# A change to a kernel

A Trainium2 kernel in Tile. Each change is traced through the code before it is run; then its result is given, and at the end why.

## The inputs

From the reference program:

~~~python
D_MODEL = 1024
BATCH = 1
SEQ = 2048
DEPTH = 2
N_MIXERS = 2
N_GLA = (DEPTH + 1) // N_MIXERS
N_RWKV = DEPTH // N_MIXERS
GLA_HEADS = 4
GLA_KEY_WIDTH = D_MODEL // 2
GLA_VAL_WIDTH = D_MODEL
GLA_DK = GLA_KEY_WIDTH // GLA_HEADS
GLA_DV = GLA_VAL_WIDTH // GLA_HEADS
GLA_GATE_RANK = 16
GLA_GATE_NORMALIZER = 16.0
GLA_CHUNK = 64
GLA_IN = 2 * GLA_KEY_WIDTH + 2 * GLA_VAL_WIDTH + GLA_GATE_RANK
RWKV_HEAD = 64
RWKV_WIDTH = D_MODEL
RWKV_HEADS = RWKV_WIDTH // RWKV_HEAD
RWKV_DECAY_RANK = 64
RWKV_ICLR_RANK = 64
RWKV_IN = 4 * RWKV_WIDTH + RWKV_DECAY_RANK + RWKV_ICLR_RANK
RMS_EPS = 1e-6
GN_EPS = 64e-5
kernel_name = "hybrid_gla_rwkv7_interleaved"
_first_inputs = setup_inputs
_narrow_inputs = setup_inputs
~~~

## The kernel

This version passes the check below. Parts that the changes do not touch are left out, as marked.

~~~python
import heapq
import math
from contextlib import ExitStack
from types import SimpleNamespace
import concourse.bass as bass
import concourse.tile as tile
from concourse import mybir
from concourse._compat import with_exitstack
F32 = mybir.dt.float32
F32R = mybir.dt.float32r
AF = mybir.ActivationFunctionType
ALU = mybir.AluOpType
PSUM = bass.MemoryType.PSUM
DRAM = bass.MemoryType.DRAM
P = 128
T = 2048
# ... lines 17 to 19 left out
NH = T // HALF
TB = 512
NTB = HALF // TB
C = 64
NC_ = TB // C
GH, GDK, GDV = 4, 128, 256
SC = 128
NS = TB // SC
# ... lines 28 to 32 left out
        "gla_post_norm", "rwkv_pre_norm", "rwkv_w_in", "rwkv_mu", "rwkv_w0", "rwkv_w_decay_up", "rwkv_a0",
        "rwkv_w_iclr_up", "rwkv_k_k", "rwkv_k_a", "rwkv_r_k", "rwkv_ln_w", "rwkv_ln_b", "rwkv_w_out",
        "rwkv_post_norm"]
_OUTS = [((1, T, D), "float32")]
def _places(*groups):
    res = {}
    for name, p in groups:
        res.update((f"{name}{j}", q) for j, q in enumerate(p)) if isinstance(p, tuple) else res.update({name: p})
    return res
class Trunk:
    def __init__(self, ctx, tc, ins, out):
        self.tc, self.nc, self.i, self.out = tc, tc.nc, ins, out
        self.sb = ctx.enter_context(tc.tile_pool(name="sb", bufs=1))
        self.pp = ctx.enter_context(tc.tile_pool(name="pp", bufs=1, space=PSUM))
        self.dr = ctx.enter_context(tc.tile_pool(name="dr", bufs=1, space=DRAM))
        self.n = 0
        self.last = {}
        self.clock, self.events = None, []
# ... lines 51 to 57 stand in the diff
        return self.sb.tile([P, *shape], dt, tag=tag, name=f"{tag}_{self.n}", bufs=self.BUFS[tag])
    def const(self, name, shape, dt=F32):
        return self.sb.tile(shape, dt, tag=name, name=name, bufs=1)
    def ps(self, tag, shape):
        self.n += 1
        return self.pp.tile(shape, F32, tag=tag, name=f"ps_{tag}_{self.n}", bufs=self.PB[tag])
    def put(self, name, fn, base=None):
        if self.clock is None:
            fn()
            return
        self.n += 1
        t = (self.clock if base is None else base) + self.PLACE[name]
        heapq.heappush(self.events, (t, self.n, fn))
    def run(self, until):
        while self.events and self.events[0][0] < until:
            self.clock, _, fn = heapq.heappop(self.events)
            fn()
        self.clock = until
    def mm(self, out, lhsT, rhs, start=True, stop=True):
        return self.nc.tensor.matmul(out, lhsT, rhs, start=start, stop=stop)
    def order(self, key, ins):
        prev = self.last.get(key)
        if prev is not None:
            self.tc.add_manual_dep(ins.ins, prev.ins.name,
                                   mybir.DependencyInfo(mybir.DependencyClass.NoSync, mybir.DependencyReason.DATA),
                                   reason="accumulation groups of one bank")
        self.last[key] = ins
    def mm3(self, out, lh, ll, rh, rl, nk, lsel, rsel, key=None, first=True, last=True):
        n = 3 * nk
        j = 0
        for k in range(nk):
            for a, b in ((lh, rh), (lh, rl), (ll, rh)):
                ins = self.mm(out, lsel(a, k), rsel(b, k), start=first and j == 0, stop=last and j == n - 1)
                if key is not None:
                    self.order(key, ins)
                j += 1
    def blocksum(self, out, hi, lo):
        self.mm(out, self.bo, hi, stop=False)
        self.mm(out, self.bo, lo, start=False)
    def split(self, src, hi, lo, quick=False):
        g = self.nc.gpsimd
        if not quick:
            g.tensor_scalar(hi, src, 1.0, 0.0, op0=ALU.mult, op1=ALU.add)
# ... lines 101 to 103 left out
        for c in (slice(0, n), slice(n, 2 * n)):
            self.nc.scalar.copy(hi[:, c], src[:, c])
            self.nc.vector.tensor_sub(lo[:, c], src[:, c], hi[:, c].bitcast(F32))
    def wfetch(self, src, a, b, quick=False, more=None, tags=("wh", "wl", None)):
# ... lines 108 to 111 left out
        st = self.t(tags[2] or ("ws", "Ti")[self.raws % 2], 1024)[:, :w]
        V = lambda t: t.rearrange("p (k c) -> p k c", k=a)
        nc.sync.dma_start(V(st)[:, :, 0:b], src.rearrange("(k p) c -> p k c", p=P))
        if more is not None:
            nc.sync.dma_start(V(st)[:, :, b:], more.rearrange("(k p) c -> p k c", p=P))
        def split():
            hi, lo = (self.t(t, 1024, dt=F32R)[:, :w] for t in tags[:2])
            if quick is not None:
                self.split(st, hi, lo, quick)
                return V(hi), V(lo)
            def part(c):
                c = slice(c * w // 3, (c + 1) * w // 3)
                nc.scalar.copy(hi[:, c], st[:, c])
                nc.gpsimd.tensor_sub(lo[:, c], st[:, c], hi[:, c].bitcast(F32))
            return V(hi), V(lo), [lambda c=c: part(c) for c in range(3)]
        return split
    def eighths(self, src, done, then):
# ... lines 129 to 131 left out
        def load(k):
            st = self.t("qs", TB)
            self.nc.sync.dma_start(st, src[k * P:(k + 1) * P, :])
            def high():
                self.nc.scalar.copy(hi[:, k, :], st)
                self.put("part.low", low)
            def low():
                self.nc.vector.tensor_sub(lo[:, k, :], st, hi[:, k, :].bitcast(F32))
                then()
            self.put("part.high", high)
        return [lambda k=k: load(k) for k in range(NK)]
    def setup(self, ahead=True):
        nc, i = self.nc, self.i
        g = nc.gpsimd
        if ahead:
            staged = [self.t("A", D) for _ in range(4)]
            gb = [self.t("bv", TB) for _ in range(2)]
# ... lines 149 to 153 left out
        ident = self.ident = self.const("ident", [P, P])
        g.memset(ident, 0.0)
        g.affine_select(out=ident, in_=ident, compare_op=ALU.not_equal, fill=1.0, base=0, pattern=[[-1, P]],
                        channel_multiplier=1)
        cc = self.cc = self.const("cc", [P, 6])
        for j, v in enumerate((1.0, 15 * math.log(2.0), GN_EPS, -0.5)):
            g.memset(cc[:, j:j + 1], v)
        self.one, self.c15, self.geps, self.nhalf = (cc[:, j:j + 1] for j in range(4))
# ... lines 162 to 165 left out
        self.ys = [[self.dr.tile([D, TB], F32, tag=f"ys_{l}_{q}", name=f"ys_{l}_{q}", bufs=1)
                    for q in range(NH * NTB)] for l in range(2)]
    def constants(self):
        nc, g, ident = self.nc, self.nc.gpsimd, self.ident
        mk = self.mask = self.const("mask", [P, P])
# ... lines 171 to 188 left out
        for h in (0, 64):
            g.tensor_scalar(cen[h:h + 64, h:h + 64], ident[h:h + 64, h:h + 64], 1.0, -1.0 / 64, op0=ALU.mult,
                            op1=ALU.add)
# ... lines 192 to 194 left out
        X = mybir.AxisListType.X
        nc.vector.tensor_reduce(m4q, ident.rearrange("p (q r c) -> p q r c", q=4, r=4), axis=X, op=ALU.add)
        nc.vector.tensor_reduce(m4, m4q.rearrange("p q r -> p r q"), axis=X, op=ALU.add)
        nc.vector.tensor_reduce(id32, ident.rearrange("p (q j) -> p j q", q=4), axis=X, op=ALU.add)
        m2 = self.m2 = self.const("m2", [P, 2])
        nc.vector.tensor_reduce(m2, m4.rearrange("p (u h) -> p u h", u=2), axis=X, op=ALU.add)
        mask16 = self.mask16 = self.const("mask16", [P, 32])
        g.memset(mask16[:, 16:32], 0.0)
        nc.vector.tensor_reduce(mask16[:, 0:1], id32[:, 16:32], axis=X, op=ALU.add)
        nc.vector.tensor_copy(mask16[:, 1:16], mask16[:, 0:1].broadcast_to([P, 15]))
# ... lines 205 to 207 left out
        self.Q = [self.t(t, GDV) for t in ("Tl", "TD", "TT", "wt")]
# ... lines 209 to 212 left out
    def params(self):
        nc, i = self.nc, self.i
        rows = self.t("L", 1024)
        vecs = [("mu", i["rwkv_mu"], 33), ("w0", i["rwkv_w0"], 8), ("a0", i["rwkv_a0"], 8), ("kk", i["rwkv_k_k"], 8),
                ("ka", i["rwkv_k_a"], 8), ("rk", i["rwkv_r_k"], 8), ("lw", i["rwkv_ln_w"], 8),
                ("lb", i["rwkv_ln_b"], 8), ("ba", i["gla_b_alpha"], 4), ("gh", i["gla_head_norm"], 2)]
        tot = sum(v[2] for v in vecs)
# ... lines 220 to 226 left out
        tp = self.ps("tp", [P, 512])
        nc.tensor.transpose(tp[:, 0:tot], rows[0:tot, 0:P], self.ident[0:tot, 0:tot])
        prm = self.const("prm", [P, tot])
        nc.vector.tensor_copy(prm, tp[:, 0:tot])
# ... lines 231 to 234 left out
        for dst, src, bias in (("omu", "mu", 1.0), ("nw0", "w0", 0.0), ("na0", "a0", 0.0), ("oka", "ka", 1.0)):
            nc.vector.tensor_scalar(self.v[dst], self.v[src], -1.0, bias, op0=ALU.mult, op1=ALU.add)
    def yrows(self, layer, half, j):
        q, c = divmod(8 * half + j, 4)
        return self.ys[layer][q][:, c * P:(c + 1) * P]
    def rstd(self, ss, n):
        nc = self.nc
        w = ss.shape[1]
        u = self.t("s1", 8)
        nc.vector.tensor_scalar(u[:, 0:w], ss, 1.0 / n, RMS_EPS, op0=ALU.mult, op1=ALU.add)
        r = self.t("s1", 8)
        nc.gpsimd.tensor_tensor(r[:, 0:w], u[:, 0:w], self.nhalf.broadcast_to([P, w]), op=ALU.pow)
        return r[:, 0:w]
    def norms(self, src, gb, done, staged=None):
# ... lines 249 to 253 left out
        if staged is None:
            pair = [self.t("A", D) for _ in range(2)]
        def square(j):
# ... lines 257 to 261 left out
            ss = self.t("s1", 8)
            ins = nc.scalar.activation(lo[:, :, j * P:(j + 1) * P], xt.rearrange("p (k c) -> p k c", k=NK), AF.Square,
                                       accum_out=ss[:, 0:1])
            if staged is None:
                self.order("start", ins)
            xts[j], rs[j] = xt, self.rstd(ss[:, 0:1], D)
        def scale(j):
            for kg in range(2):
                c2 = slice(kg * TB, (kg + 1) * TB)
                nc.vector.scalar_tensor_tensor(xts[j][:, c2], xts[j][:, c2], rs[j], gb[kg], op0=ALU.mult, op1=ALU.mult)
        def turn(j, kg):
            cols = slice(j * P, (j + 1) * P)
            tp = self.ps("tp", [P, 4, P])
            for k in range(4):
                nc.tensor.transpose(tp[:, k, :], xts[j][:, (kg * 4 + k) * P:(kg * 4 + k + 1) * P], self.ident)
            o = hi[:, kg * 4:kg * 4 + 4, cols]
            res = nc.scalar.copy(o, tp)
            nc.vector.tensor_sub(lo[:, kg * 4:kg * 4 + 4, cols], tp, o.bitcast(F32))
            return res
        return square, scale, turn
    def prenorm(self, src, gb, done):
        square, scale, turn = self.norms(src, gb, done)
        square(0)
        scale(0)
        for j in range(4):
            if j < 3:
                square(j + 1)
                scale(j + 1)
            for kg in range(2):
                yield self.PRE[0] + self.PRE[1] * (2 * j + kg)
                turn(j, kg)
    def acc(self, py, y, W):
        for k in range(NK):
            if k % 2 == 0:
                yield
            for m, (a, b) in enumerate(((0, 0), (0, 1), (1, 0))):
                self.mm(py, y[a][:, k, :], W[b][:, k, :], start=k == 0 and m == 0, stop=k == NK - 1 and m == 2)
    def outfirst(self, j, y, W):
        py = self.ps("pj", [P, TB])
        yield from self.acc(py, y, W)
        o = self.t(("kx", "rx")[j % 2], TB)
        self.nc.scalar.copy(o, py)
        self.nc.sync.dma_start(self.raw[j * P:(j + 1) * P, :], o)
    def outproj(self, take, W, g, res, dst, raw=None, g2=None, h2=None):
# ... lines 306 to 311 left out
        for ch, t in enumerate(gb2):
            nc.sync.dma_start(t, g2[0, c2(ch)].partition_broadcast(P))
        def finish(half, j, py, ss):
# ... lines 315 to 332 left out
            for ch in range(2):
                nc.vector.scalar_tensor_tensor(hs[ch], xt[ch], r, gb2[ch], op0=ALU.mult, op1=ALU.mult)
                tp = self.ps("ch", [P, 4, P])
# ... lines 336 to 344 left out
        for grp in groups:
            py = {}
# ... lines 347 to 362 left out
    def layer1out(self, x):
# ... lines 364 to 366 left out
        for ch in range(2):
            rh = self.t("R", NK, TB, dt=F32R)
            rl = self.t("R", NK, TB, dt=F32R)
            for k in range(NK):
                st = self.t(("kx", "rx")[k % 2], TB)
# ... lines 372 to 389 left out
        for _ in proj:
# ... lines 391 to 402 left out
        a(o, o, AF.Exp, scale=-1.0)
# ... lines 404 to 455 left out
    def load_alpha(self, h):
        us = self.t("us", 2, P)
        for r in (0, 16, 32):
            self.nc.sync.dma_start(us[r:r + 16, 0, :], self.i["gla_w_alpha_up"][0, :, h * P:(h + 1) * P])
        up = self.uh[0:48, 0, :]
# ... lines 461 to 463 left out
    def start(self, proj, norms, load, fetched, loaded):
        square, scale, turn = norms
# ... lines 466 to 514 left out
    def gla_proj(self, u, half, h, nxt, tbs, hT, take, ads, res):
# ... lines 516 to 528 left out
        def face(tb):
            tp = self.ps("tp", [P, NS, SC])
# ... lines 531 to 536 left out
            pz = self.ps("tp", [P, TB])
# ... lines 538 to 572 left out
        for tb, o in zip(tbs, res):
            v = o[2] = self.t("A", NS, GDV)
            pv = [self.ps(t, [P, w]) for t in ("ch", "ch", "pj", "pj")]
# ... lines 576 to 597 left out
        for which in self.feats(h, (2, 3, 4, 5)):
            W = take()
            for tb, o in zip(tbs, res):
# ... lines 601 to 607 left out
                else:
                    if u % 2 == 0:
                        if b == 0:
                            sg = self.t("ra", 2, TB)
# ... lines 612 to 617 left out
    def gla_rec(self, half, h, tb, span, q, k, v, sg, f):
        nc = self.nc
        at = lambda p: span[0] + span[1] * p
        Q = self.Q[h]
        yield at(self.REC[0])
        pt = self.ps("tp", [P, NS, SC])
# ... lines 624 to 635 left out
        pa = self.ps("tp", [P, NS, SC])
# ... lines 637 to 645 left out
        def pair(tag, x):
            t = self.t(tag, 2, GDV, dt=F32R)
            nc.scalar.copy(t[:, 0], x)
            (nc.vector if tag == "wa" else nc.gpsimd).tensor_sub(t[:, 1], x, t[:, 0].bitcast(F32))
            return t[:, 0], t[:, 1]
        def three(out, a, b, start, stop, key=None):
            for j, (x, y) in enumerate(((0, 0), (0, 1), (1, 0))):
                ins = self.mm(out, a[x], b[y], start=start and j == 0, stop=stop and j == 2)
                if key is not None:
                    self.order(key, ins)
        Qb = self.t("BK", 2, GDV)
        Qf = self.t("y", 2, GDV)
        Qn = Qb[:, 1, :]
        nc.gpsimd.tensor_scalar(Qn, Q, f[:, 4:5], 0.0, op0=ALU.mult, op1=ALU.add)
        og = [self.t("BK", 2, GDV) for _ in range(2)]
        ss = self.t("s1", 8)
        po = None
        Qhl, vhl = pair("wa", Qn), pair("qs", v[:, 0, :])
        for n in range(NS):
            yield at(self.REC[2] + self.REC[3] * n)
            if n % 2 == 0:
                po = self.ps(("y", "x")[n // 2], [P, 2, GDV])
            key = po.tensor.name
            pS = self.ps("tp", [P, GDV])
            three(pS, (kh[:, n, :], kl[:, n, :]), vhl, True, True)
            ab = [((atth[:, n, :], attl[:, n, :]), vhl), ((qh[:, n, :], ql[:, n, :]), Qhl)]
            for j, (a, b) in enumerate(reversed(ab) if n == 0 else ab):
                three(po[:, n % 2, :], a, b, j == 0, j == 1, key)
            if n < NS - 1:
                vhl = pair(("S", "qs")[n % 2], v[:, n + 1, :])
            nc.gpsimd.tensor_scalar(Qf[:, n % 2, :], Qn, f[:, n:n + 1], 0.0, op0=ALU.mult, op1=ALU.add)
            Qn = Q if n == NS - 1 else Qb[:, n % 2, :]
            nc.vector.scalar_tensor_tensor(Qn, pS, f[:, n:n + 1], Qf[:, n % 2, :], op0=ALU.mult, op1=ALU.add)
# ... lines 679 to 687 left out
        for b in range(2):
            yield at(self.REC[4] + self.REC[5] * b)
            pt = self.ps("tp", [P, NS, SC])
            for n in range(NS):
                nc.tensor.transpose(pt[:, n, :], og[n // 2][:, n % 2, b * P:(b + 1) * P], self.ident)
            oT = self.t(("sq", "BK")[b], TB)
            nc.vector.scalar_tensor_tensor(oT, pt.rearrange("p a b -> p (a b)"), self.v["gh"][:, b:b + 1], sg[b],
# ... lines 695 to 697 left out
    def shifted(self, name, pp, blk, o, then):
# ... lines 699 to 701 left out
        def last():
            nc.vector.scalar_tensor_tensor(o, pp, self.v["omu"][:, blk:blk + 1], ts[:, 0:TB], op0=ALU.mult, op1=ALU.add)
            if then is not None:
                then()
            self.put(name + ".carry", lambda: nc.gpsimd.tensor_scalar(cr, ts[:, TB:TB + 1], 1.0, 0.0, op0=ALU.mult,
                                                                      op1=ALU.add))
        def previous():
            nc.scalar.activation(ts[:, 1:TB + 1], pp, AF.Copy, scale=self.v["mu"][:, blk:blk + 1])
            self.put(name + ".sum", last)
        nc.gpsimd.tensor_scalar(ts[:, 0:1], cr, 1.0, 0.0, op0=ALU.mult, op1=ALU.add)
        self.put(name + ".mu", previous)
    def projw(self, name, hT, W, blk, o, then=None):
        pp = self.ps("pj", [P, TB])
        for k in range(NK):
            if k % 2 == 0:
                yield
            for m, (a, b) in enumerate(((0, 0), (0, 1), (1, 0))):
                self.mm(pp, W[a][:, k, :], hT[b][:, k, :], start=k == 0 and m == 0, stop=k == NK - 1 and m == 2)
        self.shifted(name, pp, blk, o, then)
    def lowrank(self, o, res):
        nc = self.nc
        H = (slice(0, 64), slice(64, 128))
        z = o[0:64, :]
        def tanh1():
            nc.scalar.activation(z, z, AF.Exp, scale=-2.0)
            self.put("tanh2", tanh2)
        def tanh2():
            nc.vector.tensor_scalar(z, z, 1.0, None, op0=ALU.add)
# ... lines 730 to 733 left out
        def tanh4():
            nc.vector.tensor_scalar(z, z, 2.0, -1.0, op0=ALU.mult, op1=ALU.add)
            self.put("high", high)
        def high():
            res.extend(self.t(t, TB, dt=F32R) for t in ("xw", "xa"))
            for h, x in zip(H, res):
                nc.scalar.copy(x[h], o[h])
            self.put("low", low)
        def low():
            for h, x in zip(H, res):
                nc.vector.tensor_sub(o[h], o[h], x[h].bitcast(F32))
            self.put("swap", swap)
        def swap():
            ps = self.ps("tp", [P, TB])
            for h in range(2):
                self.mm(ps[H[1 - h]], self.ident[H[h], H[h]], o[H[h]])
            self.put("face", lambda: face(ps))
        def face(ps):
            nc.scalar.copy(res[0][H[1]], ps[H[1]])
            nc.vector.tensor_copy(res[1][H[0]], ps[H[0]])
        self.put("tanh1", tanh1)
    def load_up(self, hp):
        i = self.i
        us = self.up = self.t("us", 2, P)
        for b, w in enumerate((i["rwkv_w_decay_up"], i["rwkv_w_iclr_up"])):
            for h in (0, 64):
                self.nc.sync.dma_start(us[h:h + 64, b, :], w[0, :, hp * P:(hp + 1) * P])
    def split_up(self, j):
        g, us = self.nc.gpsimd, self.up
        if j == 0:
            g.tensor_scalar(self.uh, us, 1.0, 0.0, op0=ALU.mult, op1=ALU.add)
            return
        for b in range(2):
            q = slice(64 * b, 64 * b + 64)
# ... lines 768 to 770 left out
    EARLY = 2
    SPAN = (0.6, 1, 1)
    END = (12, 12, 12, 12)
    def rwkv(self, g, out):
        nc, i = self.nc, self.i
        w, wo = i["rwkv_w_in"][0], i["rwkv_w_out"][0]
        off = dict(kx=8, rx=0, vx=16, sg=24, wa=32)
        steps = [(half, hp, tb) for half in range(NH) for tb in range(NTB) for hp in range(NHP)]
        N = len(steps)
        hT, W, tiles, parts = [], [], {}, []
        keys, blocks = [], []
        for n in range(-1, N + 1):
            m = n + 1
            if m < N:
                keys += [("wa", m)] * (m % NHP == 0) + [("kx", m), ("rx", m), ("vx", m)]
            if n >= N - 1:
                keys += [("out", j) for j in ((0, 1), (2, 3))[n - N + 1]]
            sg = n if n < self.EARLY else n - 1
            keys += [("sg", sg)] * (n >= 0 and (n == 0 or sg >= self.EARLY or n < self.EARLY))
# ... lines 790 to 798 left out
        def fetch():
            nxt.raw = None
            if blocks:
                src, a, b, quick = (*blocks.pop(0), False)[:4]
                st = self.t("ws", 1024)
                nc.sync.dma_start(st.rearrange("p (k c) -> p k c", k=a), src.rearrange("(k p) c -> p k c", p=P))
                nxt.raw = st, quick
        def split(name):
            if nxt.raw is None:
                return
            st, quick = nxt.raw
            pair = []
            ready.append(pair)
            def high():
                hi, lo = (self.t(t, 1024, dt=F32R) for t in ("wh", "wl"))
                pair.extend(x.rearrange("p (k c) -> p k c", k=NK) for x in (hi, lo))
                if quick:
                    self.split(st, hi, lo, True)
                    fetch()
                else:
                    nc.gpsimd.tensor_scalar(hi, st, 1.0, 0.0, op0=ALU.mult, op1=ALU.add)
                    self.put(name + ".low", lambda: low(hi, lo))
            def low(hi, lo):
                nc.gpsimd.tensor_sub(lo, st, hi.bitcast(F32))
                fetch()
            if quick:
                high()
            else:
                self.put(name + ".high", high)
        def more():
            if parts and len(blocks) < 25:
                self.put("part", parts.pop(0))
        def take(name="out"):
            split(name)
            if parts and len(blocks) >= 25 and len(blocks) % self.EVERY == 0:
                self.put("part", parts.pop(0))
            return ready.pop(0)
        def stream():
            for name, m in keys:
# ... lines 838 to 840 left out
                half, hp, tb = steps[m]
                blk = off[name] + (hp if name != "wa" else 0)
# ... lines 843 to 848 left out
                if name == "sg" and (m == 0 or hp == NHP - 1):
# ... lines 850 to 852 left out
                    else:
                        ch = q - NH * NTB
                        parts.extend(self.eighths(wo[:, ch * TB:(ch + 1) * TB], W, more))
# ... lines 856 to 859 left out
        for m, t in enumerate(self.first):
            k = slice(2 * m, 2 * m + 2)
            nc.scalar.copy(hi[:, k, :], t)
            (nc.gpsimd if m == 3 else nc.vector).tensor_sub(lo[:, k, :], t, hi[:, k, :].bitcast(F32))
        self.S = self.t("S", NHP, C)
        nc.gpsimd.memset(self.S, 0.0)
        self.ul = self.t("ul", 2, P, dt=F32R)
        for b in range(2):
            q = slice(64 - 64 * b, 128 - 64 * b)
            nc.gpsimd.tensor_scalar(self.ul[q, b, :], self.ident[q, :], 0.0, 0.0, op0=ALU.mult, op1=ALU.add)
        self.Ti = self.t("Ti", NC_, 2 * C)
        nc.gpsimd.memset(self.Ti, 0.0)
# ... lines 872 to 878 left out
        for _ in range(4 * 4 + 1):
            next(filler)
        self.clock = 0.0
        with self.tc.manual_schedule(engines={mybir.EngineType.PE, mybir.EngineType.DVE, mybir.EngineType.Activation,
                                              mybir.EngineType.Pool}):
            for n in range(N + 3):
                cnt = (12 if n == self.EARLY else 16) + self.MORE[n % NHP] * (n < N - NHP) if n + 1 < N else self.END[n + 1 - N]
                names = [f"f{c}" for c in range(16) if cnt > 12 or c % 4 != 3] + [f"e{c}" for c in range(cnt - 16)]
                for f in names:
                    self.put(f, lambda: next(filler, None), n)
                if n < N:
                    half, hp, tb = steps[n]
                    nx = steps[n + 1][1] if n + 1 < N else None, steps[n + 2][1] if n + 2 < N else None
                    self.step(n, half, hp, tb, tiles["x", n - hp], nx, tiles)
                self.run(n + 1)
            self.run(N + 9)
        self.clock = None
# ... lines 896 to 938 stand in the diff
    PRE = 0.2, 0.1
    def merge(self, *gens):
        act = [[next(g, None), j, g] for j, g in enumerate(gens)]
        while True:
            act = [a for a in act if a[0] is not None]
            if not act:
                return
            a = min(act, key=lambda a: (int(a[0] * self.SLOTS + 1e-6), a[1]))
            a[0] = next(a[2], None)
    def step(self, n, half, hp, tb, wa, nx, tiles):
        nc = self.nc
        act, dve, pool = nc.scalar, nc.vector, nc.gpsimd
        col = lambda name: self.v[name][:, hp:hp + 1]
        V3 = lambda a: a.rearrange("p (c t) -> p c t", c=NC_)
        f1 = lambda a: a.rearrange("p c t -> p (c t)")
        H = (slice(0, 64), slice(64, 128))
        hf = [slice(j * NC_ // 2, (j + 1) * NC_ // 2) for j in range(2)]
        put = lambda name, fn: self.put(name, fn, n)
        T = SimpleNamespace()
        def piece(fn):
            put(fn.__name__, fn)
        def pieces(count):
            return lambda fn: [put(f"{fn.__name__}{j}", lambda j=j: fn(j)) for j in range(count)]
        @piece
        def zero():
            T.s = self.t("s", NC_, C + 1)
            pool.memset(T.s[:, :, 0:1], 0.0)
            T.s1 = T.s[:, :, 1:C + 1]
        @piece
        def pw():
            T.pw = self.ps("tp", [P, TB])
            for u in (self.uh, self.ul):
                self.mm(T.pw, u[:, 0, :], wa[0], start=u is self.uh, stop=u is self.ul)
        @piece
        def s_exp():
            act.activation(T.s1, V3(T.pw), AF.Exp, scale=-1.0, bias=col("nw0"))
        @piece
        def s_ln():
            act.activation(T.s1, T.s1, AF.Ln, bias=self.one)
        @piece
        def s_inv():
            act.activation(T.s1, T.s1, AF.Exp, scale=-1.0)
        @piece
        def scan():
            T.ep = self.t("ce", NC_, C + 1)
            dve.tensor_tensor_scan(f1(T.ep), self.m520, f1(T.s), 0.0, op0=ALU.mult, op1=ALU.add)
        @piece
        def e_minus():
            T.em = V3(f1(T.s)[:, 0:TB])
            act.activation(T.em, T.ep[:, :, 1:C + 1], AF.Exp, scale=KAPPA)
        @piece
        def e_plus():
            act.activation(f1(T.ep), f1(T.ep), AF.Exp, scale=-KAPPA)
        @piece
        def ends():
            T.pc = self.t("cs", 8)
            pool.tensor_scalar(T.pc, T.ep[:, :, C], 1.0, 0.0, op0=ALU.mult, op1=ALU.add)
        @piece
        def pa():
            T.pa = self.ps("tp", [P, TB])
            for u in (self.uh, self.ul):
                self.mm(T.pa, u[:, 1, :], wa[1], start=u is self.uh, stop=u is self.ul)
# ... lines 1001 to 1006 left out
        def a_exp():
            T.a = self.t("a", TB)
            act.activation(T.a, T.pa, AF.Exp, scale=-1.0, bias=col("na0"))
        @piece
        def a_ln():
            act.activation(T.a, T.a, AF.Ln, bias=self.one)
        @piece
        def a_inv():
            act.activation(T.a, T.a, AF.Exp, scale=-1.0)
        @pieces(2)
        def ae(j):
            if j == 0:
                T.ae = [self.t(t, NC_ // 2, C) for t in ("TD", "TT")]
            pool.tensor_tensor(T.ae[j], V3(T.a)[:, hf[j]], T.em[:, hf[j]], op=ALU.mult)
        @piece
        def k_rate():
            pool.tensor_scalar(T.a, T.a, col("ka"), col("oka"), op0=ALU.mult, op1=ALU.add)
# ... lines 1024 to 1028 left out
        def kk():
            T.kk = self.t("kkx", TB)
            pool.tensor_scalar(T.kk, tiles["kx", n], col("kk"), 0.0, op0=ALU.mult, op1=ALU.add)
# ... lines 1032 to 1043 left out
        def pn():
            T.pn = self.ps("tp", [P, TB])
            self.blocksum(T.pn, T.hl[:, 0, :], T.hl[:, 1, :])
        @piece
        def n_ln():
            act.activation(T.sq, T.pn, AF.Ln, scale=2.0 ** 30)
        @piece
        def n_exp():
            act.activation(T.sq, T.sq, AF.Exp, scale=-0.5, bias=self.c15)
# ... lines 1053 to 1056 left out
        def bk_k():
            T.bk = self.t("bk", NC_, 3 * C)
            dve.tensor_mul(T.bk[:, :, C:2 * C], V3(T.k), T.em)
        @piece
        def ra_a():
            T.ra = self.t("ra", NC_, 2 * C)
            dve.tensor_mul(T.ra[:, :, 0:C], V3(T.kk), T.ep[:, :, 0:C])
        @pieces(2)
        def bk_b(j):
            dve.scalar_tensor_tensor(T.bk[:, hf[j], 0:C], V3(T.kk)[:, hf[j]], -1.0, T.ae[j], op0=ALU.mult, op1=ALU.mult)
        @piece
        def bk_copy():
            act.copy(T.bk[64:128, :, 2 * C:], T.bk[64:128, :, 0:C])
            T.lh = T.bk[H[0], :, 0:2 * C], T.bk[H[1], :, C:3 * C]
        @piece
        def ra_r():
            T.r = tiles["rx", n]
            pool.tensor_tensor(T.ra[:, :, C:], V3(T.r), T.ep[:, :, 1:C + 1], op=ALU.mult)
        @pieces(2)
        def pv(j):
            if j == 0:
                T.pv = self.ps("tp", [P, NC_ // 2, 2, C])
                T.v = tiles["vx", n]
            for j in (2 * j, 2 * j + 1):
                self.mm(T.pv[:, j], T.v[:, 2 * j * C:2 * (j + 1) * C], self.cen)
        @pieces(2)
        def ve(cg):
            if cg == 0:
                T.ve = [self.t("ve", 4, 2, C) for _ in range(2)]
            v = T.ve[cg]
            for e in range(2):
                for h in range(2):
                    act.copy(v[H[1 - h], e::2, h, :], T.pv[H[e], 2 * cg:2 * cg + 2, h, :])
# ... lines 1090 to 1092 left out
        @piece
        def r_high():
            T.rh = self.t("kkx", TB, dt=F32R)
            act.copy(T.rh, T.r)
        @piece
        def r_low():
            T.rl = self.t("s", TB, dt=F32R)
            dve.tensor_sub(T.rl, T.r, T.rh.bitcast(F32))
        @piece
        def pb():
            T.pb = self.ps("tp", [P, TB])
            self.blocksum(T.pb, T.rh, T.rl)
        @piece
        def bonus():
            T.bv = self.t("bv", TB)
            dve.tensor_mul(T.bv, T.pb, T.v)
        @pieces(4)
# ... lines 1110 to 1116 stand in the diff
                T.pA[cg] = [self.ps("tp", [P, 4, 2 * C]) for _ in range(2)]
            for c in (2 * j, 2 * j + 1):
                for h in range(2):
                    self.mm(T.pA[cg][h][:, c % 4, :], T.lh[h][:, c, :], T.ra[H[h], c, :])
# ... lines 1121 to 1127 stand in the diff
            if j == 0:
                T.AD = self.t("AD", 16, 2, NC_)
# ... lines 1130 to 1136 stand in the diff
                T.pB = [self.ps("tp", [P, NC_, C]) for _ in range(2)]
            for c in range(4 * j, 4 * j + 4):
                for h in range(2):
                    nc.tensor.transpose(T.pB[h][:, c, :], T.lh[h][:, c, :], self.ident[H[h], H[h]])
        @pieces(2)
        def tokens(h):
            if h == 0:
                T.BK = [self.t("BK", 4, 2, C) for _ in range(2)]
            for cg in range(2):
                act.copy(T.BK[cg][:, :, h, :], T.pB[h][:, cg * 4:cg * 4 + 4, :])
        @piece
        def lanes():
            L = self.t("L", 1024)
            T.L = L[:, 0:512].rearrange("p (t s) -> p t s", t=16)
            T.M = L[:, 512:768].rearrange("p (t s) -> p t s", t=16)
            T.E = L[:, 768:1024].rearrange("p (i m) -> p i m", i=32)
            dve.transpose(T.L, T.AD.rearrange("p t u c -> p (t u) c").unsqueeze(2).broadcast_to([P, 32, 2, NC_]))
        @pieces(2)
        def pick(u):
            if u == 0:
                dve.tensor_scalar(T.M, T.L[:, :, 0:16], self.m2[:, 0:1], None, op0=ALU.mult)
            else:
                dve.scalar_tensor_tensor(T.M, T.L[:, :, 16:32], self.m2[:, 1:2], T.M, op0=ALU.mult, op1=ALU.add)
        @pieces(28)
        def elim(j):
            s = 1 + j // 2
            m = 15 - s
            if j % 2 == 0:
                T.u = self.t("pp", 72)[:, 0:m * s].rearrange("p (t j) -> p t j", t=m)
                dve.tensor_mul(T.u, T.M[:, s + 1:16, s:s + 1].broadcast_to([P, m, s]),
                               T.M[:, s:s + 1, 0:s].broadcast_to([P, m, s]))
# ... lines 1168 to 1170 left out
        def unit_diag():
            pool.memset(T.M.rearrange("p t s -> p (t s)")[:, 0:256:17], 1.0)
        @pieces(4)
        def spread(j):
            half, u = divmod(j, 2)
            o, x, k = T.E[:, 16 * u:16 * u + 16, :], T.M[:, :, 8 * half:8 * half + 8], self.m4[:, 2 * u + half:2 * u + half + 1]
            if half == 0:
                dve.tensor_scalar(o, x, k, None, op0=ALU.mult)
            else:
                dve.scalar_tensor_tensor(o, x, k, o, op0=ALU.mult, op1=ALU.add)
        @piece
        def inv_t():
            T.TD = self.t("TD", NC_, 32)
            dve.transpose(T.TD.rearrange("p c (r m) -> p m r c", r=4), T.E.rearrange("p i m -> p m i"))
        @piece
        def inv_tt():
            T.TT = self.t("TT", NC_, 32)
            dve.transpose(f1(T.TT), f1(T.TD))
        @piece
        def pL():
            T.pL = self.ps("x", [P, NC_, 32])
            for c in range(NC_):
# ... lines 1193 to 1199 stand in the diff
            dve.tensor_mul(T.W, T.pL, self.mask16.unsqueeze(1).broadcast_to([P, NC_, 32]))
        @piece
        def pM():
            T.pM = self.ps("x", [P, NC_, 32])
            for c in range(NC_):
                for q in range(4):
                    q = slice(32 * q, 32 * q + 32)
                    self.mm(T.pM[q, c, :], T.TT[q, c, :], T.W[q, c, :])
        @piece
        def inv_add():
            dve.tensor_add(T.TD, T.pM, T.TD)
        @piece
        def inv_tt2():
            dve.transpose(f1(T.TT), f1(T.TD))
        @piece
        def pW():
            T.pW = self.ps("x", [P, NC_, 32])
# ... lines 1217 to 1223 stand in the diff
                T.wt = self.t("wt", NC_, 32)
            a1 = slice(64 * h + 32, 64 * h + 64)
            act.copy(T.wt[a1], T.pW[a1])
        @pieces(4)
        def Ti(q):
            b = slice(32 * q, 32 * q + 32)
            if q < 2:
                act.copy(self.Ti[b, :, b], T.TD[b])
            else:
                pool.tensor_scalar(self.Ti[b, :, b], T.TD[b], 1.0, 0.0, op0=ALU.mult, op1=ALU.add)
        @piece
        def pT():
            T.pT = self.ps("x", [P, NC_, 32])
            for c in range(NC_):
                for h in range(2):
                    a1 = slice(64 * h + 32, 64 * h + 64)
                    self.mm(T.pT[a1, c, :], T.TT[a1, c, :], T.wt[a1, c, :])
        @pieces(2)
        def Tl(h):
# ... lines 1243 to 1253 stand in the diff
                T.X0 = self.t("sq", 4, 2 * C)
            if j == 2:
# ... lines 1256 to 1262 stand in the diff
            if cg:
                T.pX1 = pX
            else:
                T.pX0 = pX
# ... lines 1267 to 1324 stand in the diff
            act.activation(T.y2, T.y, AF.Square)
        @piece
        def y_high():
            T.yh = self.t("sq", TB, dt=F32R)
            act.activation(T.yh, T.y, AF.Square)
        @piece
        def y_low():
            T.yl = self.t("a", TB, dt=F32R)
            dve.tensor_sub(T.yl, T.y2, T.yh.bitcast(F32))
        @piece
        def pg():
            T.pg = self.ps("ch", [P, TB])
            self.blocksum(T.pg, T.yh, T.yl)
        @piece
        def g_ln():
            act.activation(T.y2, T.pg, AF.Ln, scale=1.0 / C, bias=self.geps)
        @piece
        def g_exp():
            act.activation(T.y2, T.y2, AF.Exp, scale=-0.5)
        @piece
        def y_norm():
            pool.tensor_tensor(T.y, T.y, T.y2, op=ALU.mult)
        @piece
        def y_bonus():
            dve.scalar_tensor_tensor(T.y, T.y, col("lw"), T.bv, op0=ALU.mult, op1=ALU.add)
        @piece
        def sg_exp():
            T.g = tiles["sg", n]
            act.activation(T.y2, T.g, AF.Exp, scale=-1.0)
        @piece
        def sg_ln():
            act.activation(T.y2, T.y2, AF.Ln, bias=self.one)
        @piece
        def sg_inv():
            act.activation(T.y2, T.y2, AF.Exp, scale=-1.0)
        @piece
        def sg_mul():
            pool.tensor_tensor(T.g, T.g, T.y2, op=ALU.mult)
        @piece
        def y_gate():
            dve.scalar_tensor_tensor(T.g, T.y, col("lb"), T.g, op0=ALU.add, op1=ALU.mult)
            nc.sync.dma_start(self.ys[1][NTB * half + tb][hp * P:(hp + 1) * P, :], T.g)
# ... lines 1367 to 1391 left out
~~~

## The check

Each version is built for the chip and then run in the instruction-level simulator with its race detector on. The run must end, and the outputs must be finite and agree with the reference within bounds. A version can fail by a data race, a semaphore race, a deadlock, NaN or inf, wrong values, a read of memory that it has not written, or a refusal by the build. The simulator fills memory that was never written with NaN and refuses most reads of bytes that still belong to an earlier tile. Tile gives a tile its slot at its first write; tiles of one tag take their slots in the order in which the code first writes them, while other ready work may be reordered; a deadlock over slots is found when the kernel is built.

## Change 1, to the kernel above

~~~diff
--- before.py
+++ after.py
@@ -51,7 +51,7 @@
         self.raws = 0
     BUFS = dict(R=4, S=1, ul=1, ws=1, Ti=1, wh=2, wl=2, qs=1, A=5, ra=3, ve=5, BK=4, bk=1, kx=2, rx=2, vx=2, sg=2, bv=3, ts=1, s=1, ce=1,
                 a=1, kkx=1, sq=1, y=1, AD=1, L=1, Tl=1, TD=1, TT=1, pp=1, wt=1, wa=1, xw=1, xa=1, us=1,
-                st=4, cs=4, s1=8)
+                cs=4, s1=8)
     PB = dict(pj=2, tp=2, x=1, ch=2, y=1)
     def t(self, tag, *shape, dt=F32):
         self.n += 1
@@ -896,43 +896,44 @@
         for _ in filler:
             pass
     END = (12, 12, 12, 12)
-    PLACE = _places(
-        ("TX", (1.9642, 1.9856, 2.2823, 2.3628)), ("Ti", (1.7211, 1.8763, 1.6703, 1.9007)), ("Tl", (1.8994, 1.8838)),
-        ("X", (1.7106, 1.7241, 1.6413, 1.9238)), ("a_exp", 0.1197), ("a_inv", 0.1681), ("a_ln", 0.1216),
-        ("ae", (0.1924, 0.2177)), ("alpha", (1.8582, 1.9247, 2.3329, 2.1147)), ("bk_b", (0.4215, 0.4536)),
+    PLACE = _places( ("Ti", (1.7211, 1.8763, 1.6703, 1.9007)), ("Tl", (1.8994, 1.8838)),
+        ("X", (1.7106, 1.7241, 1.6413, 1.9238)), ("a_exp", 0.157), ("a_inv", 0.1681), ("a_ln", 0.158),
+        ("ae", (0.1924, 0.2177)), ("bk_b", (0.4215, 0.4536)),
         ("bk_copy", 0.4550), ("bk_k", 0.3998), ("bonus", 1.0840), ("diag", (0.6751, 0.7248, 0.7507, 0.7475)),
         ("e", (0.3702, 0.1433, 0.4119, 0.3762)), ("e_minus", 0.1244), ("e_plus", 0.2538),
         ("elim", (0.8700, 0.8890, 0.8899, 0.8950, 0.8963, 0.9509, 0.9536, 0.9633, 0.9637, 0.9830, 1.0073, 1.0099,
           1.0675, 1.0742, 1.1112, 1.1136, 1.1287, 1.1307, 1.1308, 1.1347, 1.1495, 1.1496, 1.1617, 1.1898, 1.1903,
           1.2292, 1.2729, 1.2730)),
-        ("ends", 0.4197), ("ev", (2.0257, 2.1421, 2.2822, 2.3566, 2.4895, 2.6762, 2.7407, 2.8442)),
+        ("ends", 0.4197),
         ("f", (0.1851, 0.0000, 0.1017, 0.6747, 0.3522, 0.8974, 0.4961, 0.4790, 0.6567, 0.3299, 0.4693, 0.2685,
           0.7641, 0.2393, 0.8354, 1.1372)),
-        ("face", 0.0152), ("g_exp", 3.6018), ("g_ln", 3.5776), ("high", 0.0429), ("inv_add", 1.6624),
+        ("face", 0.0152), ("g_exp", 2.63), ("g_ln", 2.62), ("high", 0.0429), ("inv_add", 1.6624),
         ("inv_t", 1.4268), ("inv_tt", 1.5042), ("inv_tt2", 1.7010), ("k_mul", 0.3125), ("k_rate", 0.2612),
         ("kk", 0.0000), ("kk_high", 0.2197), ("kk_low", 0.2613), ("kk_sq", 0.2037), ("kx.carry", 0.0000),
         ("kx.high", 0.0333), ("kx.low", 0.0090), ("kx.mu", 0.0000), ("kx.sum", 0.0925), ("lanes", 0.7937),
         ("low", 0.1144), ("low16", 1.4848), ("mask", (0.6106, 0.6639, 0.7474, 0.7436)), ("n_exp", 0.3252),
-        ("n_ln", 0.3236), ("next_state", (2.0869, 2.2337, 2.3229, 2.4517, 2.5656, 2.7072, 2.7806, 3.0673)),
+        ("n_ln", 0.3236),
         ("out.high", 0.0681), ("out.low", 0.0065), ("pA", (0.5597, 0.5762, 0.6998, 0.6999)), ("pB", (0.7726, 0.8133)),
-        ("pL", 1.4802), ("pM", 1.6082), ("pS", (2.0839, 2.1967, 2.3133, 2.4004, 2.5610, 2.6770, 2.7713, 2.8443)),
-        ("pT", 1.8743), ("pW", 1.7057), ("pX", (1.9072, 2.0258)), ("pa", 0.1004), ("part", 0.0158),
-        ("part.high", 0.1685), ("part.low", 0.0069), ("pb", 0.9748),
-        ("pe", (1.9641, 2.1317, 2.2414, 2.3499, 2.4894, 2.6092, 2.7138, 2.7895)), ("pg", 3.5349),
-        ("pick", (0.8325, 0.8476)), ("pn", 0.3124), ("pv", (0.1330, 0.2176)), ("pw", 0.0000), ("r_high", 0.5036),
+        ("pL", 1.4802), ("pM", 1.6082),
+        ("pT", 1.8743), ("pW", 1.7057), ("pX", (1.9072, 2.0258)), ("pa", 0.1550), ("part", 0.0158),
+        ("part.high", 0.1685), ("part.low", 0.0069), ("pb", 0.9748), ("pg", 2.6),
+        ("pick", (0.8325, 0.8476)), ("pn", 0.3124), ("pv", (0.94, 0.95)), ("pw", 0.0000), ("r_high", 0.5036),
         ("r_low", 0.7926), ("r_mul", 0.4681), ("ra_a", 0.4276), ("ra_r", 0.4661), ("rx.carry", 0.0791),
         ("rx.high", 0.0388), ("rx.low", 0.0414), ("rx.mu", 0.0264), ("rx.sum", 0.0900), ("s_exp", 0.0737),
         ("s_inv", 0.1069), ("s_ln", 0.1015), ("scan", 0.1217), ("sg.carry", 0.0037), ("sg.high", 0.0510),
-        ("sg.low", 0.0981), ("sg.mu", 0.1311), ("sg.sum", 0.0444), ("sg_exp", 3.7623), ("sg_inv", 3.7631),
-        ("sg_ln", 3.7630), ("sg_mul", 3.8291),
-        ("sp", (1.8477, 2.1139, 2.2822, 2.3505, 2.5049, 2.6862, 2.7138, 2.8313)),
+        ("sg.low", 0.0981), ("sg.mu", 0.1311), ("sg.sum", 0.0444), ("sg_exp", 2.68), ("sg_inv", 2.7),
+        ("sg_ln", 2.69), ("sg_mul", 2.72),
         ("spread", (1.2802, 1.2833, 1.4209, 1.2856)), ("state", 1.4350), ("swap", 0.3499), ("tanh1", 0.0548),
         ("tanh2", 0.1303), ("tanh3", 0.0000), ("tanh4", 0.0103), ("tokens", (0.8611, 0.9166)), ("unit", 0.4181),
-        ("unit_diag", 1.0995), ("up", (0.5939, 0.6638, 0.9101)), ("ve", (0.3293, 0.4031)), ("vx.carry", 0.0949),
+        ("unit_diag", 1.0995), ("up", (0.5939, 0.6638, 0.9101)), ("ve", (0.945, 0.97)), ("vx.carry", 0.0949),
         ("vx.high", 0.0035), ("vx.low", 0.1693), ("vx.mu", 0.0639), ("vx.sum", 0.0403), ("wa.carry", 0.0000),
         ("wa.high", 0.0479), ("wa.low", 0.0106), ("wa.mu", 0.0761), ("wa.sum", 0.0037), ("wt", (1.8476, 1.8477)),
-        ("y_bonus", 3.7435), ("y_copy", 3.0224), ("y_gate", 3.9107), ("y_high", 3.4326), ("y_low", 3.4564),
-        ("y_norm", 3.6978), ("y_sq", 3.4327), ("zero", 0.0000),
+        ("y_bonus", 2.67), ("y_copy", (2.40, 2.52)), ("y_gate", 2.75), ("y_high", 2.56), ("y_low", 2.58),
+        ("y_norm", 2.65), ("y_sq", 2.55), ("zero", 0.0000), ("Z", (2.03, 2.06)), ("alpha", (1.93, 1.94, 1.95, 1.96)),
+        ("eye", (1.935, 1.945, 1.955, 1.965)), ("turn", (2.0, 2.04)), ("turned", (2.02, 2.05)),
+        ("pG", (2.07, 2.08, 2.12, 2.13)), ("G", (2.09, 2.10, 2.14, 2.15)),
+        ("pS", (2.17, 2.21, 2.25, 2.29, 2.33, 2.37, 2.41, 2.45)), ("next_state", (2.18, 2.22, 2.26, 2.30, 2.34, 2.38, 2.42, 2.46)),
+        ("py", (2.36, 2.49)),
     )
     SLOTS = 16
     REC = 0.09, 0.15, 0.35, 0.13, 0.9, 0.05
@@ -1110,7 +1111,7 @@
         def pA(j):
             cg = j // 2
             if j == 0:
-                T.A = [self.t("A", 4, 2, 2 * C) for _ in range(2)]
+                T.A = [self.t("A", 4, 2, 2, C) for _ in range(2)]
             if j == 0:
                 T.pA = {}
             if j % 2 == 0:
@@ -1121,7 +1122,8 @@
         @pieces(4)
         def mask(j):
             cg, h = divmod(j, 2)
-            dve.tensor_mul(T.A[cg][:, :, h, :], T.pA[cg][h], self.mask.unsqueeze(1).broadcast_to([P, 4, 2 * C]))
+            V = lambda a: a.rearrange("p c (b t) -> p c b t", b=2)
+            dve.tensor_mul(T.A[cg][:, :, :, h, :], V(T.pA[cg][h]), V(self.mask.unsqueeze(1).broadcast_to([P, 4, 2 * C])))
         @pieces(4)
         def diag(j):
             cg, h = divmod(j, 2)
@@ -1130,7 +1132,7 @@
             for b in range(2):
                 q = slice(64 * h + 32 * b, 64 * h + 32 * b + 32)
                 act.copy(T.AD[q, :, :, cg * 4:cg * 4 + 4].rearrange("p t u c -> p c u t"),
-                         T.A[cg][q, :, h, 32 * b:32 * b + 32].rearrange("p c (u t) -> p c u t", u=2))
+                         T.A[cg][q, :, 0, h, 32 * b:32 * b + 32].rearrange("p c (u t) -> p c u t", u=2))
         @pieces(2)
         def pB(j):
             if j == 0:
@@ -1193,7 +1195,7 @@
                 for h in range(2):
                     for b in range(2):
                         q = slice(64 * h + 32 * b, 64 * h + 32 * b + 32)
-                        self.mm(T.pL[q, c, :], T.A[c // 4][q, c % 4, h, 32 * b:32 * b + 32], T.TD[q, c, :])
+                        self.mm(T.pL[q, c, :], T.A[c // 4][q, c % 4, 0, h, 32 * b:32 * b + 32], T.TD[q, c, :])
         @piece
         def low16():
             T.W = self.t("Tl", NC_, 32)
@@ -1217,7 +1219,7 @@
             for c in range(NC_):
                 for h in range(2):
                     a0, a1 = slice(64 * h, 64 * h + 32), slice(64 * h + 32, 64 * h + 64)
-                    self.mm(T.pW[a1, c, :], T.A[c // 4][a0, c % 4, h, 32:64], T.TD[a0, c, :])
+                    self.mm(T.pW[a1, c, :], T.A[c // 4][a0, c % 4, 0, h, 32:64], T.TD[a0, c, :])
         @pieces(2)
         def wt(h):
             if h == 0:
@@ -1243,11 +1245,6 @@
             a1 = slice(64 * h + 32, 64 * h + 64)
             act.copy(self.Ti[a1, :, 64 * h:64 * h + 32], T.pT[a1])
         @pieces(4)
-        def alpha(j):
-            cg, h = divmod(j, 2)
-            pool.tensor_scalar(T.A[cg][H[h], :, h, 0:C], T.ra[H[h], cg * 4:cg * 4 + 4, 0:C], 1.0, 0.0, op0=ALU.mult,
-                               op1=ALU.add)
-        @pieces(4)
         def X(j):
             cg, h = divmod(j, 2)
             if j == 0:
@@ -1256,7 +1253,7 @@
                 T.X1 = self.t("a", 4, 2 * C)
             X = T.X1 if cg else T.X0
             act.copy(X[H[h], :, 0:C], T.BK[cg][H[h], :, h, :])
-            act.copy(X[H[h], :, C:], T.A[cg][H[h], :, h, C:])
+            act.copy(X[H[h], :, C:], T.A[cg][H[h], :, 1, h, :])
         @pieces(2)
         def pX(cg):
             pX = self.ps("x", [P, 4, 2 * C])
@@ -1267,58 +1264,70 @@
             X = T.X1 if cg else T.X0
             for cc in range(4):
                 self.mm(pX[:, cc, :], self.Ti[:, 4 * cg + cc, :], X[:, cc, :])
+        @pieces(2)
+        def Z(cg):
+            T.Z[cg] = T.X1 if cg else T.X0
+            act.copy(T.Z[cg], T.pX1 if cg else T.pX0)
         @pieces(4)
-        def TX(j):
+        def alpha(j):
             cg, h = divmod(j, 2)
-            pX = T.pX1 if cg else T.pX0
-            act.copy(T.BK[cg][H[h], :, h, :], pX[H[h], :, 0:C])
-            act.copy(T.A[cg][H[h], :, h, C:], pX[H[h], :, C:])
-        T.S, T.sp, T.pe, T.pS = {0: self.S[:, hp, :]}, {}, {}, {}
+            pool.tensor_scalar(T.A[cg][H[h], :, :, h, :], T.ra[H[h], cg * 4:cg * 4 + 4, :].rearrange("p c (b t) -> p c b t", b=2), 1.0, 0.0, op0=ALU.mult, op1=ALU.add)
+        @pieces(4)
+        def eye(j):
+            cg, h = divmod(j, 2)
+            pool.tensor_scalar(T.BK[cg][H[h], :, h, :], self.ident[H[h], H[h]].unsqueeze(1).broadcast_to([64, 4, C]), 1.0,
+                               0.0, op0=ALU.mult, op1=ALU.add)
+        @pieces(2)
+        def turn(cg):
+            T.pt[cg] = self.ps("tp", [P, 4, 2, C])
+            for cc in range(4):
+                nc.tensor.transpose(T.pt[cg][:, cc], T.A[cg][:, cc, 0].rearrange("p h t -> p (h t)"), self.ident)
+        @pieces(2)
+        def turned(cg):
+            act.copy(T.A[cg][:, :, 0], T.pt[cg])
+        @pieces(4)
+        def pG(j):
+            cg = j // 2
+            if j % 2 == 0:
+                T.pG[cg] = [self.ps("tp", [P, 4, 2 * C]) for _ in range(2)]
+            for cc in (2 * (j % 2), 2 * (j % 2) + 1):
+                for h in range(2):
+                    self.mm(T.pG[cg][h][:, cc, :], T.A[cg][H[h], cc, 0].rearrange("p h t -> p (h t)"), T.Z[cg][H[h], cc, :])
+        @pieces(4)
+        def G(j):
+            cg, h = divmod(j, 2)
+            for o, x in ((T.BK[cg][:, :, h, :], slice(0, C)), (T.A[cg][:, :, 1, h, :], slice(C, 2 * C))):
+                dve.tensor_add(o, T.pG[cg][h][:, :, x], o)
+        T.Z, T.pt, T.pG, T.pS, T.py = {}, {}, {}, {}, {}
         @piece
         def state():
-            act.copy(T.ve[0][H[0], 0, 0, :], T.S[0][H[0]])
-            act.copy(T.ve[0][H[1], 0, 1, :], T.S[0][H[1]])
-        @pieces(NC_)
-        def sp(c):
-            T.sp[c] = self.t("st", C)
-            pool.tensor_scalar(T.sp[c], T.S[c], T.pc[:, c:c + 1], 0.0, op0=ALU.mult, op1=ALU.add)
-        @pieces(NC_)
-        def pe(c):
-            cg, cc = divmod(c, 4)
-            T.pe[c] = self.ps("ch", [P, C])
-            for h in range(2):
-                self.mm(T.pe[c][H[h]], T.A[cg][:, cc, h, 0:C], T.ve[cg][:, cc, h, :])
-        @pieces(NC_)
-        def ev(c):
-            cg, cc = divmod(c, 4)
-            act.copy(T.ve[cg][H[0], cc, 0, :], T.pe[c][H[0]])
-            act.copy(T.ve[cg][H[1], cc, 1, :], T.pe[c][H[1]])
+            act.copy(T.ve[0][H[0], 0, 0, :], self.S[H[0], hp, :])
+            act.copy(T.ve[0][H[1], 0, 1, :], self.S[H[1], hp, :])
         @pieces(NC_)
         def pS(c):
             cg, cc = divmod(c, 4)
-            T.pS[c] = self.ps("ch", [P, C])
-            for h in range(2):
-                self.mm(T.pS[c][H[h]], T.BK[cg][:, cc, h, :], T.ve[cg][:, cc, h, :])
-            if c == 0:
-                T.py = self.ps("y", [P, NC_, C])
-            key = T.py.tensor.name
-            for h in range(2):
-                self.order((key, h), self.mm(T.py[H[h], c, :], T.S[c][H[h]], T.ra[H[h], c, C:], stop=False))
-            for h in range(2):
-                self.order((key, h), self.mm(T.py[H[h], c, :], T.ve[cg][:, cc, h, :], T.A[cg][:, cc, h, C:], start=False))
+            T.pS[c] = self.ps("ch", [P, 2, C])
+            self.mm(T.pS[c], T.BK[cg][:, cc], T.ve[cg][:, cc])
         @pieces(NC_)
         def next_state(c):
-            p_c = T.pc[:, c:c + 1]
-            if c < NC_ - 1:
-                v = T.ve[(c + 1) // 4][:, (c + 1) % 4]
-                for h in range(2):
-                    dve.scalar_tensor_tensor(v[H[h], h, :], T.pS[c][H[h]], p_c[H[h]], T.sp[c][H[h]], op0=ALU.mult, op1=ALU.add)
-            T.S[c + 1] = self.t("st", C) if c < NC_ - 1 else self.S[:, hp, :]
-            dve.scalar_tensor_tensor(T.S[c + 1], T.pS[c], p_c, T.sp[c], op0=ALU.mult, op1=ALU.add)
-        @piece
-        def y_copy():
-            T.y = self.t("y", TB)
-            act.copy(T.y, f1(T.py))
+            for h in range(2):
+                o = T.ve[(c + 1) // 4][H[h], (c + 1) % 4, h, :] if c < NC_ - 1 else self.S[H[h], hp, :]
+                x, k = T.pS[c][H[h], h, :], T.pc[H[h], c:c + 1]
+                if h == 0:
+                    dve.tensor_scalar(o, x, k, None, op0=ALU.mult)
+                else:
+                    act.activation(o, x, AF.Copy, scale=k)
+        @pieces(2)
+        def py(cg):
+            T.py[cg] = self.ps("y", [P, 4, 2, C])
+            for cc in range(4):
+                self.mm(T.py[cg][:, cc], T.ve[cg][:, cc], T.A[cg][:, cc, 1])
+        @pieces(2)
+        def y_copy(cg):
+            if cg == 0:
+                T.y = self.t("y", TB)
+            for h in range(2):
+                act.copy(V3(T.y)[H[h], cg * 4:cg * 4 + 4], T.py[cg][H[h], :, h, :])
         @piece
         def y_sq():
             T.y2 = self.t("ce", TB)
~~~

### Trace

1. The diff, in order.
 - `BUFS` drops `st`.
 - `PLACE` drops `TX`, `sp`, `pe`, `ev`. It adds `Z`, `eye`, `turn`, `turned`, `pG`, `G`, `py`, and splits `y_copy`. It moves `pa`, `a_exp`, `a_ln`, `pv`, `ve`, `alpha`, `pS`, `next_state` and the y and sg tails.
 - `T.A` becomes `[4, 2, 2, C]`, ordered chunk, a/r block, head, column. `mask`, `diag`, `pL`, `pW`, `X` are reindexed.
 - `Z` copies pX back over X0/X1 (tags `sq`, `a`).
 - `alpha` writes both blocks; `eye` writes BK.
 - `turn`, `turned`, `pG`, `G` use PSUM tag `tp`.
 - `pS` (tag `ch`), `py` (tag `y`), `next_state` and `y_copy` are rewritten.

2. Layout. `T.lh` is (b,k) for head 0 and (k,b) for head 1, so rows `H[h]` of pA are b rows and the other half k rows. `V(T.pA[cg][h])` is [P,4,2,64], written to `T.A[cg][:, :, :, h, :]`, the same shape. Block 0 is a, block 1 is r. `diag`, `pL`, `pW` read block 0 with head h; `X` reads block 1. The old columns 0:C and C: map exactly. Every element is written by the four masks. `mask` has three free dimensions, within the ISA's 4-D pattern.

3. Does `alpha` or `eye` destroy something still needed? Last readers of b·a and b·r: `diag` 0.75, `pL` 1.4802, `pW` 1.7057, `X` up to 1.9238. `alpha` starts at 1.93 and `eye` at 1.935. X also reads BK rows `H[h]` before `eye`. All readers come first.

4. Algebra. After `alpha`, block 0 column group h holds alpha on rows `H[h]` and k·a on the other rows. `turn` transposes 128x128, giving rows (h,t). For h=1, columns 0:64 are k·a and 64:128 alpha. `pG` multiplies rows `H[h]` (64x128) by Z rows `H[h]` (64x128), giving 128x128 with alpha rows back on `H[h]`. `G` adds columns 0:C to BK (identity on `H[h]`, k on the rest) and C: to A block 1 (r on `H[h]`, k·r on the rest). So BK've is S plus the corrections plus k'v, and `next_state` scales it by `pc`. This equals the old pe/ev/pS chain with E substituted.

5. `pS` makes a [2C, 2C] product; the useful parts are `T.pS[c][H[h], h, :]`, as read. c=0 writes `ve[0][H[h],1,h]`; c=3 writes `ve[1][H[h],0,h]`; c=7 writes `self.S[H[h],hp]`. `state` seeds chunk 0 at 1.435, after `ve` at 0.97. `ve` fills only `H[1-h]`, so every row of each chunk is written before its `pS`. `py(0)` at 2.36 follows `next_state(2)` at 2.26; `py(1)` at 2.49 follows `next_state(6)` at 2.42. `y_copy` takes the diagonal blocks. Each matmul is a complete group with default start, so no open group loses its bits.

6. Operand legality. PSUM is read only by ACT and DVE; `alpha` and `eye` on Pool use SBUF. pG, pS and py outputs stay in one 2 KiB bank. `pS` and `py` pass a 3-D stationary operand such as `T.BK[cg][:, cc]`, contiguous over 128 elements. A 3-D output beside a 2-D operand already occurs in `pv`, but a 3-D stationary operand and a 3-D transpose output do not appear among the printed lines. The Trainium skill does not say whether the builder accepts these; the hardware pattern can express them.

7. Tag `x` has one slot. `pX(1)` at 2.0258 comes before `Z(0)` at 2.03, the last reader of pX0. Does that lock? PE waits for ACT's `Z(0)`, which needs only `pX(0)` and earlier ACT work (`turned(0)` 2.02, needing `turn(0)` at 2.0). Nothing there needs PE work after `pX(1)`. It is a stall, not a cycle.

8. Tag `tp` has two slots. Near a step boundary: pb (1.9748) is held until `bonus` of its step, at 2.084 relative to the older step. `turn(0)` 2.0 takes the slot freed by `ve(1)`. `pw` waits for `turned(0)`. `turn(1)` 2.04 then finds pb and pw live. pw is released by `s_exp` 2.0737, behind `turned(1)` 2.05 on ACT, so only `bonus` on DVE can free a slot. A cycle arises if a DVE piece before 0.084 waits on an ACT piece after 0.05.

9. Test that. `elim` at 0.0675 and 0.0742 needs only DVE/Pool data. The fourth key of an ordinary step completes at 0.0 (call 16): sg, with mu 0.1311 and sum 0.1755, harmless. vx ending at 0.8974 has its sum at 0.0016. `wa` ending at 0.0 would have mu 0.0761 and sum 0.0798, a cycle. With four extras in the step where `wa` is first key, it ends at 0.1851; its chain of about 0.798 then reaches `face` at 0.983, before `pw`. `MORE` is left out, but ending at 0.2393 would miss `pw`, so the e calls fit there. The `part.high`/`part.low` chain could fall inside the window (a start at 0.6747 gives 1.0502), but its actual start is in left-out lines. This stays a residual risk.

10. The rest of `tp`: `pG(0)` needs the slots of `turn(1)` and pw, freed by `turned(1)` and `s_exp`; `pG(2)` 2.12 follows G 2.09/2.10; `pa` 0.155 follows G 2.15; pv 0.94 follows tokens 0.9166; swap near 0.97 is freed by face before `turn(0)`. No cycle on the printed lines.

11. SBUF single slots. `a`: Z1 is read until `pG(3)` 2.13, next `a_exp` 2.157; yl 2.58 to pg 2.6, next X1 2.6413. `sq`: Z0 until 2.08, next kk_sq 2.2037; yh 2.56 to 2.6, next X0 2.7106. `ce`: ep last read 2.4661, y2 from 2.55 to 2.72. `y`: 2.40 to 2.75. The moved times fit these gaps. A, BK and ve peak at four of 5, 4 and 5.

12. Is `tiles["sg", n]` present at 2.68? Ordinary: sg n-1 ends at n+1.18, that is 2.18 relative. The last one: batch N ends N+0.8974, sum by N+1.07, needed at N+1.68. Present.

13. DVE and ACT halves of `next_state` read one bank in different quadrants (rows 0-63 and 64-127). The PSUM page lets different quadrants run together, and Tile orders same-bank pairs anyway.

14. Weighing: algebra, rows and lifetimes hold. The remaining doubts are a slot deadlock round `turn(1)` and a builder objection to the 3-D operands. The riskiest access is `turn(1)`'s write to `tp`, closed by `bonus` releasing pb on DVE. The forecast is a pass, with deadlock the likeliest failure.

Verdict before the run: it passes the check (chance of passing: 74 in 100).

### Result

The version passed the check.

## Why change 1 passed

A near version deadlocked:

~~~text
DeadlockException: Deadlock detected!
Tile qs_2435_10454 (needed by I-10455, InstDMACopy from kernel.py::134) is waiting for a slot of tag 'qs' of pool 'sb' (bufs=1); all of that tag's slots are held by qs_2367_10180.
Tile us_2474_10679 (needed by I-10680, InstDMACopy from kernel.py::760) is waiting for a slot of tag 'us' of pool 'sb' (bufs=1); all of that tag's slots are held by us_2166_10128.
Tile ws_2412_10343 (needed by I-10344, InstDMACopy from kernel.py::804) is waiting for a slot of tag 'ws' of pool 'sb' (bufs=1); all of that tag's slots are held by ws_2374_10198.
[cut]
~~~

From that version to this one (the hunks that bear on the fault; one other is left out):

~~~diff
--- before.py
+++ after.py
@@ -898,5 +898,5 @@
     END = (12, 12, 12, 12)
     PLACE = _places( ("Ti", (1.7211, 1.8763, 1.6703, 1.9007)), ("Tl", (1.8994, 1.8838)),
-        ("X", (1.7106, 1.7241, 1.6413, 1.9238)), ("a_exp", 0.1197), ("a_inv", 0.1681), ("a_ln", 0.1216),
+        ("X", (1.7106, 1.7241, 1.6413, 1.9238)), ("a_exp", 0.157), ("a_inv", 0.1681), ("a_ln", 0.158),
         ("ae", (0.1924, 0.2177)), ("bk_b", (0.4215, 0.4536)),
         ("bk_copy", 0.4550), ("bk_k", 0.3998), ("bonus", 1.0840), ("diag", (0.6751, 0.7248, 0.7507, 0.7475)),
@@ -916,23 +916,23 @@
         ("out.high", 0.0681), ("out.low", 0.0065), ("pA", (0.5597, 0.5762, 0.6998, 0.6999)), ("pB", (0.7726, 0.8133)),
         ("pL", 1.4802), ("pM", 1.6082),
-        ("pT", 1.8743), ("pW", 1.7057), ("pX", (1.9072, 2.0258)), ("pa", 0.1004), ("part", 0.0158),
-        ("part.high", 0.1685), ("part.low", 0.0069), ("pb", 0.9748), ("pg", 3.5349),
-        ("pick", (0.8325, 0.8476)), ("pn", 0.3124), ("pv", (0.1330, 0.2176)), ("pw", 0.0000), ("r_high", 0.5036),
+        ("pT", 1.8743), ("pW", 1.7057), ("pX", (1.9072, 2.0258)), ("pa", 0.1550), ("part", 0.0158),
+        ("part.high", 0.1685), ("part.low", 0.0069), ("pb", 0.9748), ("pg", 2.6),
+        ("pick", (0.8325, 0.8476)), ("pn", 0.3124), ("pv", (0.94, 0.95)), ("pw", 0.0000), ("r_high", 0.5036),
         ("r_low", 0.7926), ("r_mul", 0.4681), ("ra_a", 0.4276), ("ra_r", 0.4661), ("rx.carry", 0.0791),
         ("rx.high", 0.0388), ("rx.low", 0.0414), ("rx.mu", 0.0264), ("rx.sum", 0.0900), ("s_exp", 0.0737),
         ("s_inv", 0.1069), ("s_ln", 0.1015), ("scan", 0.1217), ("sg.carry", 0.0037), ("sg.high", 0.0510),
-        ("sg.low", 0.0981), ("sg.mu", 0.1311), ("sg.sum", 0.0444), ("sg_exp", 3.7623), ("sg_inv", 3.7631),
-        ("sg_ln", 3.7630), ("sg_mul", 3.8291),
+        ("sg.low", 0.0981), ("sg.mu", 0.1311), ("sg.sum", 0.0444), ("sg_exp", 2.68), ("sg_inv", 2.7),
+        ("sg_ln", 2.69), ("sg_mul", 2.72),
         ("spread", (1.2802, 1.2833, 1.4209, 1.2856)), ("state", 1.4350), ("swap", 0.3499), ("tanh1", 0.0548),
         ("tanh2", 0.1303), ("tanh3", 0.0000), ("tanh4", 0.0103), ("tokens", (0.8611, 0.9166)), ("unit", 0.4181),
-        ("unit_diag", 1.0995), ("up", (0.5939, 0.6638, 0.9101)), ("ve", (0.3293, 0.4031)), ("vx.carry", 0.0949),
+        ("unit_diag", 1.0995), ("up", (0.5939, 0.6638, 0.9101)), ("ve", (0.945, 0.97)), ("vx.carry", 0.0949),
         ("vx.high", 0.0035), ("vx.low", 0.1693), ("vx.mu", 0.0639), ("vx.sum", 0.0403), ("wa.carry", 0.0000),
         ("wa.high", 0.0479), ("wa.low", 0.0106), ("wa.mu", 0.0761), ("wa.sum", 0.0037), ("wt", (1.8476, 1.8477)),
-        ("y_bonus", 3.7435), ("y_copy", (3.0, 3.02)), ("y_gate", 3.9107), ("y_high", 3.4326), ("y_low", 3.4564),
-        ("y_norm", 3.6978), ("y_sq", 3.4327), ("zero", 0.0000), ("Z", (2.03, 2.06)), ("alpha", (1.93, 1.94, 1.95, 1.96)),
+        ("y_bonus", 2.67), ("y_copy", (2.40, 2.52)), ("y_gate", 2.75), ("y_high", 2.56), ("y_low", 2.58),
+        ("y_norm", 2.65), ("y_sq", 2.55), ("zero", 0.0000), ("Z", (2.03, 2.06)), ("alpha", (1.93, 1.94, 1.95, 1.96)),
         ("eye", (1.935, 1.945, 1.955, 1.965)), ("turn", (2.0, 2.04)), ("turned", (2.02, 2.05)),
         ("pG", (2.07, 2.08, 2.12, 2.13)), ("G", (2.09, 2.10, 2.14, 2.15)),
-        ("pS", (2.11, 2.2, 2.3, 2.4, 2.5, 2.6, 2.7, 2.8)), ("next_state", (2.12, 2.21, 2.31, 2.41, 2.51, 2.61, 2.71, 2.81)),
-        ("py", (2.62, 2.85)),
+        ("pS", (2.17, 2.21, 2.25, 2.29, 2.33, 2.37, 2.41, 2.45)), ("next_state", (2.18, 2.22, 2.26, 2.30, 2.34, 2.38, 2.42, 2.46)),
+        ("py", (2.36, 2.49)),
     )
     SLOTS = 16
~~~

The first place where the near version locks is `pG(2)`/`pG(3)` at 2.12 and 2.13. They are the last readers of `T.Z[1]`, which is `X1` in the only slot of tag `a`, and they need both `tp` slots. The line that keeps this right has `("a_exp", 0.157)`, together with `("pa", 0.1550)`. Two steps later these fall at 2.157 and 2.155, after `G` at 2.14 and 2.15.

The near version had `pa` 0.1004 and `a_exp` 0.1197, so 2.1004 and 2.1197. `pa` held one `tp` slot until `a_exp` read it. `a_exp` waited for slot `a`, and so for `pG(3)`. `pG(2)` waited for the second `tp` slot.

Two later cycles were also removed:
- **`ve`:** the sixth tile, at 2.4031, needed `py(0)` at 2.62. That sat behind `pS(4)` at 2.5, whose input from `next_state(3)` was behind that `ve` on ACT.
- **PSUM `y`:** `py(1)` at 2.85 waited for `y_copy(0)` at 3.0. ACT first had `Tl` at 2.8838, which waits for `pT` at 2.8743, behind `py(1)`.

The printed part of the message names only blocked DMA tiles of `qs`, `us` and `ws`, likely downstream. The deciding rule comes from the code: slot counts, and the fixed order of PE, DVE, ACT and Pool in `manual_schedule`.

On a chip. No chip run of this version is shown, and a pass in the simulator leaves that open.

The trace in hindsight. Steps 10 and 11 decided it: "pa 0.155 follows G 2.15", and `a` free after `pG(3)` 2.13 before 2.157. Step 11's peak of four `ve` tiles closes the second cycle. Step 14 ranked `turn(1)` as the riskiest; the place where the near version locks was `a_exp` against `pG`. No step tested the single PSUM slot of tag `y`; 2.36, 2.40, 2.49, 2.52 keep it clear. The result settles step 6's doubt about 3-D operands for the builder and simulator, and step 9's about slot cycles. Step 9 rested on left-out `MORE` and stream lines. The named deadlock is absent here.

To carry over. When pieces in a manually ordered schedule are retimed, place every user of each one-slot or two-slot tag on one clock, later steps included. Check that no allocation comes before the release it needs when that release sits behind it on another engine.
